# A change to a kernel

A Trainium2 kernel in raw Bass. Each change is traced through the code before it is run; then its result is given, and at the end why.

## The inputs

From the reference program:

~~~python
D_MODEL = 1024
BATCH = 1
SEQ = 512
DEPTH = 2
CTX_LEN = 256
GRID_W = 64
N_EVEN = (DEPTH + 1) // 2
N_ODD = DEPTH // 2
N_MOD = 9
D_FF = 2816
NORM_EPS = 1e-6
NEG_INF = -1e30
ROPE_BASE = 10000.0
NA_HEADS = 8
NA_HD = 64
NA_WIN_H = 8
NA_WIN_W = 16
NA_QB_W = 16
NA_KB_W = NA_QB_W + NA_WIN_W
NA_PROJ = 3 * NA_HEADS * NA_HD
DN_HEADS = 4
DN_DK = 128
DN_DV = 128
DN_CONV = 5
DN_CHUNK = 64
DN_QKV = DN_HEADS * (2 * DN_DK + DN_DV)
DN_PROJ = DN_QKV + DN_HEADS * DN_DV + 4 * DN_HEADS
EVEN_PROJ = NA_PROJ + DN_PROJ
EVEN_MIX_W = NA_HEADS * NA_HD + DN_HEADS * DN_DV
SWA_HEADS = 16
SWA_KV_HEADS = 4
SWA_HD = 64
SWA_WINDOW = 128
SWA_BLOCK = 128
ODD_PROJ = (SWA_HEADS + 2 * SWA_KV_HEADS) * SWA_HD
ODD_MIX_W = SWA_HEADS * SWA_HD
kernel_name = "hybrid_na_deltanet_swa_prefix_dit"
_drawn_inputs = setup_inputs
def setup_inputs(seed: int = 0) -> dict:
    key = jax.random.key(seed)
    ks = jax.random.split(key, 20)
    f32 = jnp.float32
    def nrm(k, shape, fan_in, gain=1.0):
        return jax.random.normal(k, shape, f32) * (gain * fan_in ** -0.5)
    dt = jnp.exp(jax.random.uniform(ks[14], (N_EVEN, 2, DN_HEADS), f32, math.log(1e-3), math.log(1e-1)))
    return {
        "x": jax.random.normal(ks[0], (BATCH, SEQ, D_MODEL), f32),
        "c": jax.random.normal(ks[1], (BATCH, D_MODEL), f32),
        "ctx": jax.random.normal(ks[2], (BATCH, CTX_LEN, D_MODEL), f32),
        "c_ctx": jax.random.normal(ks[3], (D_MODEL,), f32),
        "ada_w": nrm(ks[4], (DEPTH, D_MODEL, N_MOD * D_MODEL), D_MODEL, 0.5),
        "ada_b": 0.02 * jax.random.normal(ks[5], (DEPTH, N_MOD * D_MODEL), f32),
        "norm_g": 1.0 + 0.02 * jax.random.normal(ks[6], (DEPTH, 3, D_MODEL), f32),
        "ffn_w_up": nrm(ks[7], (DEPTH, 2, D_MODEL, 2 * D_FF), D_MODEL),
        "ffn_w_down": nrm(ks[8], (DEPTH, 2, D_FF, D_MODEL), D_FF),
        "even_w_in": nrm(ks[9], (N_EVEN, D_MODEL, EVEN_PROJ), D_MODEL),
        "even_w_out": nrm(ks[10], (N_EVEN, EVEN_MIX_W, D_MODEL), EVEN_MIX_W),
        "na_rpb": 0.1 * jax.random.normal(ks[11], (N_EVEN, NA_HEADS, 2 * NA_WIN_H - 1, 2 * NA_WIN_W - 1), f32),
        "dn_conv_w": nrm(ks[12], (N_EVEN, DN_CONV, DN_QKV), DN_CONV),
        "dn_a_log": jnp.log(jax.random.uniform(ks[13], (N_EVEN, 2, DN_HEADS), f32, 1.0, 16.0)),
        "dn_dt_bias": dt + jnp.log(-jnp.expm1(-dt)),
        "dn_norm_w": 1.0 + 0.02 * jax.random.normal(ks[15], (N_EVEN, DN_DV), f32),
        "odd_w_in": nrm(ks[16], (N_ODD, D_MODEL, ODD_PROJ), D_MODEL),
        "odd_w_out": nrm(ks[17], (N_ODD, ODD_MIX_W, D_MODEL), ODD_MIX_W),
        "swa_sink": jax.random.normal(ks[18], (N_ODD, SWA_HEADS), f32),
        "final_norm_g": 1.0 + 0.02 * jax.random.normal(ks[19], (D_MODEL,), f32),
    }
def setup_inputs(seed=0):
    import zlib
    import numpy as np
    out = dict(_drawn_inputs(seed))
    spreads = {}
    factors = {'norm_g': 7.243,
     'na_rpb': 23.609,
     'dn_norm_w': 8.0,
     'swa_sink': 8.0,
     'final_norm_g': 8.127}
    for name, (base, spread) in spreads.items():
        noise = np.random.default_rng([zlib.crc32(name.encode()), seed]).standard_normal(out[name].shape)
        drawn = base * np.exp(spread * noise) if base else spread * noise
        out[name] = __import__('jax').numpy.asarray(drawn.astype(out[name].dtype))
    for name, factor in factors.items():
        out[name] = (out[name] * factor).astype(out[name].dtype)
    return out
~~~

## The kernel

This version passes the check below. Parts that the changes do not touch are left out, as marked.

~~~python
import numpy as np
import concourse.bass as bass
from concourse import mybir
from contextlib import ExitStack
D = 1024
T_LAT, T_CTX = 512, 256
T = T_LAT + T_CTX
P = 128
KD = D // P
DEPTH = 2
N_MOD = 9
D_FF = 2816
# ... lines 13 to 16 left out
NA_HEADS, DN_HEADS, SWA_HEADS, SWA_KV = 8, 4, 16, 4
HD = 64
GRID_W, ROWS = 64, T_LAT // 64
NA_PROJ = 3 * NA_HEADS * HD
# ... lines 21 to 28 left out
NEG = -1e30
# ... lines 30 to 38 left out
def ffn_products(layer, f):
    items = []
    j = 0
    for part, n in enumerate(PARTS):
# ... lines 43 to 47 left out
def insert_before(items, match, extra):
    at = next(i for i, x in enumerate(items) if x[:len(match)] == match)
# ... lines 50 to 52 left out
def ada_plan(items):
    plan = {}
    def over(chosen, chunks):
        for c, chunk in enumerate(chunks):
            plan.setdefault(chosen[len(chosen) * c // len(chunks)], []).append(chunk)
    at = [i for i, x in enumerate(items) if x[0] in ("gate", "up", "down") and x[1:3] == (0, 0)][FUSED:]
    n = next(k for k, i in enumerate(at) if items[i][0] == "down")
    over(at[:n], ada_chunks(0, [2]))
    over(at[n:-2], ada_chunks(0, range(3, N_MOD)))
    over([i for i, x in enumerate(items) if x[0] in ("gate", "up", "down") and x[1:3] == (0, 1)][:-2],
# ... lines 63 to 70 left out
    if mixers:
        s += odd_products()
    s += late(5, ffn_products(1, 1)) + [("norm", 6)]
    return s
SCAN = [[4, 5, 0, 1, 2, 3], [5, 4, 3, 2, 1, 0]]
STEPS = T // P
LEVELS = 7
# ... lines 78 to 84 stand in the diff
        late = units[k - PT_LAG:k - PT_LAG + 1] if k >= PT_LAG else []
        items += [("PT", u) for u in late]
        items += [("S", u) for u in units[k:k + 1]]
        items += [("O", u) for u in late]
    return items
def group_of(u):
    return u // 4 if u < 24 else 6 + (u - 24) // 2
def first_of_group(u):
    return u % (4 if u < 24 else 2) == 0
def last_of_group(u):
    return u % (4 if u < 24 else 2) == (3 if u < 24 else 1)
def even_products():
    s = [("proj", 0, w, i) for w in ("dq", "dk", "dv") for i in range(4)] + [("proj", 0, "ab", 0)]
    s = s[:1] + [("norm", 1)] + s[1:]
    s += [("proj", 0, "z", 0), ("abt",)] + [("proj", 0, "z", i) for i in range(1, 4)]
# ... lines 100 to 123 stand in the diff
    s = []
    order = [("proj", 1, w, i) for w, n in (("k", 2), ("q", 8)) for i in range(n)]
    for i, x in enumerate(order):
        s.append(x)
        if i == 0:
            s.append(("norm", 4))
        else:
            s.append(("rope", i - 1))
        if i == 1:
            s += [("proj", 1, "v", 0), ("proj", 1, "v", 1)]
# ... lines 134 to 137 left out
def weight_slots(items):
    out = []
    for x in items:
        if x[0] in ("gate", "up", "out", "proj"):
            out.append((x, KD, 16 if x[2] == "ab" else P))
        elif x[0] == "down":
            out.append((x, PARTS[x[3]], P))
    return out
def build(nc, a, out, items):
# ... lines 147 to 149 left out
    slot_of = {x: n for n, (x, _, _) in enumerate(slots)}
    slot_at = np.concatenate([[0], np.cumsum([P * k * w for _, k, w in slots])]).tolist()
    number = {x: i for i, x in enumerate(items)}
    plan = ada_plan(items)
    ada_order = ada_chunks(0, [0]) + [c for i in sorted(plan) for c in plan[i]]
    ada_no = {c: n for n, c in enumerate(ada_order)}
    term_no = {c[:2]: n for n, c in enumerate([c for c in ada_order[ADA_FIRST:] if c[2] == KD - 1])}
    on_dve = lambda n: 2 * n
    norm_no = {x: i for i, x in enumerate([x for x in items if x[0] == "norm"])}
    glu_no = {x[1:]: i for i, x in enumerate([x for x in items if x[0] == "up"])}
    no = {kind: {x: i for i, x in enumerate([x for x in items if x[0] == kind])} for kind in {x[0] for x in items}}
    conv_no = {x: i for i, x in enumerate([x for x in items if x[0] == "proj" and x[2] in ("dq", "dk", "dv")])}
    stage_no = {x: i for i, x in enumerate([x for x in items if x[0] == "proj" and x[2] in ("z", "nq", "nk", "nv")])}
    odd_no = {x: i for i, x in enumerate([x for x in items if x[0] == "proj" and x[1] == 1])}
    pt_act_no = {x: i + 1 for i, x in enumerate([x for x in items if x[0] == "PT" and not 16 <= x[1] < 24])}
    proj_order = [x for x in items if x[0] == "proj" and x[1] == 0]
    res_no = {x: i for i, x in enumerate([x for x in items if x[0] in RESIDUAL])}
# ... lines 167 to 184 left out
    with ExitStack() as ctx:
        def sb(name, shape, dt=f32):
            return ctx.enter_context(nc.sbuf_tensor(name, shape, dt))
        def sem(name):
            return ctx.enter_context(nc.semaphore(name))
# ... lines 190 to 200 left out
        ident = sb("ident", [P, P])
        eps = sb("eps", [P, 1])
        rows = sb("rows", [P, 40])
# ... lines 204 to 233 left out
        o_acc = db("o_acc", [P, STEPS, 4 * P])
        masks = db("masks", [P, 4 + 2 * LEVELS, P])
        cacc = [db(f"cacc{i}", [P, T]) for i in range(2)]
        n_small = STEPS * 8
        ab, decay, beta, gc, eg, nbe, kdec, egl = (db(n, [P, STEPS, 16 if n == "ab" else 8])
                                               for n in ("ab", "g", "beta", "gc", "eg", "nbe", "kdec", "egl"))
        sp_a, sp_e, ea = db("sp_a", [P, STEPS, 8]), db("sp_e", [P, STEPS, 8]), db("ea", [P, 8])
# ... lines 241 to 244 left out
        nv = vb("nv", [P, 4, T])
# ... lines 246 to 254 left out
        sw_k, sw_vt = ob("sw_k", [P, 2, T]), ob("sw_vt", [P, STEPS, 2 * P])
# ... lines 256 to 266 left out
        dE, dEM, dEQ, dA, dAT, dQS = ([wb(f"{n}{i}", [P, 4, P]) for i in range(4)] for n in ("dE", "dEM", "dEQ", "dA", "dAT", "dQS"))
        guard.close()
        dX, dY, dN, dQK = dEM, dE, dA, dEQ
        dVb, dKd, dVn = dX, dN, dAT
        dS = [cacc[d][:, 0:4 * P].rearrange("p (h e) -> p h e", e=P) for d in range(2)]
        zt = [t[:, 0:4 * P] for t in (std, sumsq, sq[0], sq[1])]
        o_square = [rstd[:, 1 + P * hd:1 + P * hd + P] for hd in range(4)]
        l2_flat = o_acc[:, :, :].rearrange("p t c -> p (t c)")
        l2_sq = [l2_flat[:, T * i:T * i + T] for i in range(2)]
        l2_root, l2_inverse = l2_flat[:, 2 * T:3 * T], l2_flat[:, 3 * T:4 * T]
        m8 = ada_w[2][:, 0:6 * P].rearrange("p (b r c k) -> p b r c k", b=3, r=ROWS, c=4)
        bias_raw = [ada_w[i][:, 0:4 * P].rearrange("p (a r c k) -> p a r c k", a=2, r=ROWS, c=4) for i in range(2)]
        bias_out = [ada_w[i][:, 4 * P:8 * P] for i in range(2)]
# ... lines 280 to 285 stand in the diff
        bias_hbm = nc.dram_tensor("bias_hbm", (3, NA_HEADS, ROWS, 16, ROWS, 32), f32, kind="Internal").ap()
        psum = ctx.enter_context(nc.psum_tensor("psum", [P, 4096], f32))
        x_loaded, c_loaded, const_loaded = [sem(f"x_loaded{i}") for i in range(KD)], sem("c_loaded"), sem("const_loaded")
        c_cols_loaded, terms_loaded = sem("c_cols_loaded"), sem("terms_loaded")
        scale_loaded = [sem(f"scale_loaded{i}") for i in range(KD)]
        c_cols_ready, scale_one_set, start_gain, start_shift = (sem(n) for n in
            "c_cols_ready scale_one_set start_gain start_shift".split())
        start_product_done = sem("start_product_done")
        raw_loaded = [sem(f"raw_loaded{i}") for i in range(RAW_SLOTS)]
        start_loaded = [sem(f"start_loaded{i}") for i in range(ADA_FIRST)]
        ada_loaded = [sem(f"ada_loaded{i}") for i in range(ADA_BUFS)]
        ada_summed = sem("ada_summed")
        ada_biased = sem("ada_biased")
        hi_split, lo_split = sem("hi_split"), sem("lo_split")
        product_done = sem("product_done")
        sc_ready, eps_set = sem("sc_ready"), sem("eps_set")
        mod_ready = sem("mod_ready")
        squared, sq_summed, std_ready, rstd_ready = sem("squared"), sem("sq_summed"), sem("std_ready"), sem("rstd_ready")
        silu_done, glu_done, a_hi, a_lo = sem("silu_done"), sem("glu_done"), sem("a_hi"), sem("a_lo")
        h_updated = sem("h_updated")
        late_hi, late_lo, shift_hi, shift_lo = sem("late_hi"), sem("late_lo"), sem("shift_hi"), sem("shift_lo")
        ones_set, scaled, conv_biased, ab_biased = sem("ones_set"), sem("scaled"), sem("conv_biased"), sem("ab_biased")
        (conv_centre, conv_tap, convolved, staged, l2_squared, l2_std, l2_inv, l2_done, ab_read, gate_chain, gates_ready,
         cum_read, cum_scaled) = (sem(n) for n in
            "conv_centre conv_tap convolved staged l2_squared l2_std l2_inv l2_done ab_read gate_chain gates_ready cum_read cum_scaled".split())
        (dif_done, decay_ready, em_ready, eq_ready, lmat_done, a_ready, at_ready, qk_ready, x1_ready, y1_ready, n_ready, y_ready,
         x_ready, vb_ready, kd_ready, r_ready, qs_ready, vn_ready, s_ready, o_part, o_ready) = (sem("dn_" + n) for n in
            "dif_done decay_ready em_ready eq_ready lmat_done a_ready at_ready qk_ready x1_ready y1_ready n_ready y_ready x_ready vb_ready kd_ready r_ready qs_ready vn_ready s_ready o_part o_ready".split())
# ... lines 314 to 319 stand in the diff
        rpb_loaded, rpb_scaled, rpb_stored, bias_masked, bias_zeroed = (sem(n) for n in
            "rpb_loaded rpb_scaled rpb_stored bias_masked bias_zeroed".split())
        raw_bias_loaded = [sem(f"raw_bias_loaded{i}") for i in range(2)]
        bias_stored = [sem(f"bias_stored{i}") for i in range(2)]
        sink_scaled, sink_set, wmask_loaded = sem("sink_scaled"), sem("sink_set"), sem("wmask_loaded")
        (max_done, neg_max, exp_done, p0_normed, p1_normed, pt_act, pt_dve, inv_done, y_hi, y_lo, v_read, odd_read, rope_mul,
         rope_done) = (sem("at_" + n) for n in
            "max_done neg_max exp_done p0_normed p1_normed pt_act pt_dve inv_done y_hi y_lo v_read odd_read rope_mul rope_done".split())
        abs_done = sem("dn_abs_done")
        spilled_by = [sem(f"spilled_by{i}") for i in range(2)]
        out_ready, out_stored = sem("out_ready"), [sem(f"out_stored{i}") for i in range(2)]
        def work(x):
            return 2 * (x[1] % 2) + x[2]
        def group(x):
            return 2 * x[1] + x[2]
        def released(x):
            kind = x[0]
            n = no[kind][x] + 1
            if x in scaled_no:
                return [(scaled, scaled_no[x] + 1)]
            if kind == "start":
                return [(start_gain, KD)]
            if kind in RESIDUAL:
                return [(h_updated, res_no[x] + 1)]
            if kind == "dnV" and x[1] == LAST:
                return [(vb_ready, n)]
            if kind == "dnK":
                return [(r_ready, group(x) - 1), (qs_ready, group(x) - 1)]
            if kind == "S":
                return [(max_done, 2 * x[1] + 2)]
            if kind == "O":
                return [(y_lo, group_of(x[1]) + 1)]
            if kind == "PT":
# ... lines 353 to 358 stand in the diff
                      "cum": cum_read, "dnA": lmat_done, "dnN": n_ready, "dnY": y_ready, "dnX": x_ready, "dnV": kd_ready,
                      "dnU": vn_ready, "dnO": o_ready, "dny": dny_read, "vt": v_read, "rope": rope_done, "abt": ab_read}[kind], n)]
        place, turn = {}, 0
# ... lines 362 to 368 stand in the diff
                place[x] = (4 + 2 * x[2], 1 if kind == "dnU" or x[:2] == ("dnO", LAST) else 2)
            elif kind == "dny":
                place[x] = (5 + 2 * (DNY.index(x[1]) % 2), 1)
            elif x[:2] == ("vt", 0):
                place[x] = (2 - 2 * (x[2] % 2), 2)
            elif kind == "S":
                place[x] = (0, 4) if x[1] >= 24 else (2 * (x[1] % 2), 2)
            elif kind == "PT":
                place[x] = (4, 3 if x[1] >= 24 else 2 if x[1] < 16 else 1)
            elif kind == "O":
                place[x] = (7 if x[1] >= 24 else 6 + group_of(x[1]) % 2, 1)
            elif kind in ("vt", "start"):
                place[x] = (6 if kind == "start" else 4, 2)
            else:
                place[x] = (2 * (turn % 4), 2)
                turn += x != ("norm", 0)
        tenants, before = {}, {}
        for x in items:
            banks = range(place[x][0], sum(place[x]))
            before[x] = list(dict.fromkeys(tenants[b] for b in banks if b in tenants))
            if x[0] == "O":
                mine = [y for y in before[x] if y[0] == "O" and (y[1] < 24) == (x[1] < 24)]
                if mine:
                    before[x] = [("O", 4 * group_of(x[1]) - 5)] if x[1] < 24 else [("O", 24 + 2 * (group_of(x[1]) - 6) - 3)]
                    before[x] = [y for y in before[x] if first_of_group(x[1]) and y in number and (y[1] < 24) == (x[1] < 24)]
                x = next(("O", u) for u in range(x[1], 56) if last_of_group(u))
            tenants.update({b: x for b in banks})
        def banks_of(x):
            return psum[:, 512 * place[x][0]:512 * sum(place[x])]
        def start_bank(k):
            return banks_of(("start",))[:, 512 * (k % 2):512 * (k % 2) + 2]
        def segs_of(x):
# ... lines 401 to 404 left out
            return [LAT] if x[:2] == ("out", 1) or x[:3] == ("proj", 1, "q") else [LAT, CTX]
        def x_before(*match):
            at = next(i for i, x in enumerate(items) if x[:len(match)] == match)
# ... lines 408 to 469 left out
        def scores(x, a_):
            pair = banks_of(x)
# ... lines 472 to 502 left out
        def per_head(t, tile, d):
            return t[:, tile, 4 * d:4 * d + 4].unsqueeze(2).to_broadcast([P, 4, P])
# ... lines 505 to 523 left out
        U, STRICT, LEVEL = [0, 1], [2, 3], [4, 4 + LEVELS]
        def pair4(pair, half):
            return pair[:, 512 * half:512 * half + 512].rearrange("p (h s) -> p h s", s=P)
        block = ctx.enter_context(nc.Block())
        @block.sync
        def _(sp):
# ... lines 530 to 547 left out
            for dst, src in ((mean_w, "mean_w"), (ones_w, "ones_w"), (ident, "ident"), (dn_w, "dn_w")):
                sp.dma_start(dst[:, :], a[src]).then_inc(const_loaded, 16)
            sp.dma_start(rows[:, :], a["rows"].to_broadcast([P, 40])).then_inc(const_loaded, 16)
# ... lines 551 to 563 left out
                o, i = divmod(n, 4)
                sp.dma_start(ada_w[n % 2][:, 0:4 * P].rearrange("p (a k) -> p a k", a=2),
                             bias_hbm[o, 2 * i:2 * i + 2].rearrange("h r c a k -> (r c) h (a k)")).then_inc(raw_bias_loaded[n % 2], 16)
            def store_bias(n):
                o, i = divmod(n, 4)
                sp.wait_ge(bias_masked, n + 1)
                sp.dma_start(bias_final[o, i], bias_out[n % 2]).then_inc(bias_stored[n % 2], 16)
# ... lines 571 to 576 stand in the diff
                for w in range(2):
                    sp.dma_start(nqk[:, w, :, cols], scratch[4 + 4 * w:8 + 4 * w, :, cols].rearrange("k p t -> p k t")) \
                        .then_inc(nqk_loaded, 16)
            asked = [ADA_FIRST]
            def load_ada(last):
                upto = ADA_FIRST + sum(len(plan[i]) for i in plan if i <= last)
                for n in range(asked[0], upto):
# ... lines 584 to 586 left out
            for x in items:
                load_ada(number[x] if x[0] == "norm" and norm_no[x] else number[x] - ADA_LAG)
                if x in slot_of:
                    load_raw(slot_of[x] + (RAW_LEAD if x[0] == "proj" and x[1] == 0 else 0))
                if x[0] in ("gate", "up") and x[1:3] == (0, 0) and "dnA" in no:
# ... lines 592 to 597 left out
                    elif windows and x[5] >= 10:
                        if x[5] == 10 and x[0] == "gate":
                            sp.wait_ge(table_made, 16 * 16)
                        for wnd in windows[:8]:
                            window(*wnd)
                        windows = windows[8:]
# ... lines 604 to 609 stand in the diff
                    for q in range(len(zt)):
                        load_z(q)
                if x == ("dnO", LAST - 1, 1):
                    sp.wait_ge(product_done, number[("dnK", LAST - 1, 1)] + 1)
                    for cols in (slice(P, 3 * P), slice(4 * P, 6 * P)):
                        load_nv(cols)
                        load_nqk(cols)
                if x == ("dnV", LAST, 1):
                    sp.wait_ge(product_done, number[x] + 1)
                    for cols in (slice(0, P), slice(3 * P, 4 * P)):
                        load_nv(cols)
                if x == ("dnK", LAST, 1):
                    sp.wait_ge(product_done, number[x] + 1)
                    for cols in (slice(0, P), slice(3 * P, 4 * P)):
                        load_nqk(cols)
                    for q in range(len(zt), STEPS):
                        sp.wait_ge(dny_read, q - len(zt) + 1)
                        load_z(q)
                if x[0] == "proj" and x[1] == 0:
                    k = proj_order.index(x) - 12
                    if k == 0:
                        sp.wait_ge(bias_made, 16 * 3 * ROWS * NA_HEADS)
                        sp.wait_ge(ada_summed, on_dve(ADA_FIRST + sum(len(c) for i, c in plan.items() if i < number[x])))
# ... lines 633 to 646 left out
                if x == ("proj", 1, "k", 0):
                    sp.wait_ge(h_updated, res_no[x_before("proj", 1)] + 1)
# ... lines 649 to 659 left out
        def _(pool):
# ... lines 661 to 664 left out
            def split_up_to(n_slots):
                while done[0] < min(n_slots, len(slots)):
# ... lines 667 to 670 left out
                    nc.gpsimd.tensor_tensor(wl[n % SPLIT_SLOTS][:, 0:k * w], raw[n % RAW_SLOTS][:, 0:k * w],
                                            wh[n % SPLIT_SLOTS][:, 0:k * w].bitcast(f32), ALU.subtract).then_inc(lo_split, 1)
# ... lines 673 to 676 left out
            for x in items:
# ... lines 678 to 682 left out
                if x[0] == "dnA":
# ... lines 684 to 687 left out
                    nc.gpsimd.tensor_tensor(dEM[b][:, :, :], dE[b][:, :, :], over_heads(STRICT[d]), ALU.mult).then_inc(em_ready, 1)
                    nc.gpsimd.tensor_tensor(dEQ[b][:, :, :], dE[b][:, :, :], over_heads(U[d]), ALU.mult).then_inc(eq_ready, 1)
# ... lines 690 to 715 left out
                if x[0] == "S":
                    u = x[1]
                    if u >= 24:
# ... lines 719 to 725 left out
                        nc.gpsimd.tensor_copy(prob_o[u % PROBS][:, :, 0:1], sink8[:, 2 * t:2 * t + 2].unsqueeze(2)).then_inc(sink_set, 1)
# ... lines 727 to 731 left out
        def _(act):
            done = [0]
            def split_up_to(n_slots):
                while done[0] < min(n_slots, len(slots)):
# ... lines 736 to 738 left out
                    if n >= SPLIT_SLOTS:
                        act.wait_ge(product_done, number[slots[n - SPLIT_SLOTS][0]] + 1)
# ... lines 741 to 762 left out
            def y_high(x):
                u = x[1]
                act.wait_ge(product_done, number[x] + 1)
# ... lines 766 to 789 left out
            def conv_silu(c):
                if 0 <= c < 12:
                    act.wait_ge(conv_tap, 4 * c + 4)
                    nc.scalar.activation(dqkv[:, c // 4, c % 4, :], cacc[c % 2][:, :], ACT.Silu).then_inc(convolved, 1)
# ... lines 794 to 865 left out
            def gates():
# ... lines 867 to 872 left out
                nc.scalar.activation(ea[:, :], rows[:, 0:8], ACT.Exp).then_inc(gate_chain, 1)
                nc.scalar.activation(beta[:, :, :], ab[:, :, 8:16], ACT.Sigmoid).then_inc(gate_chain, 1)
            act.dma_start(c_cols[:, :, :], a["c_cols"]).then_inc(c_cols_loaded, 16)
            act.dma_start(cb[:, :, :].rearrange("p v k -> p (v k)"), a["cs"].to_broadcast([P, 2 * D])).then_inc(c_loaded, 16)
# ... lines 877 to 891 left out
            for x in items:
# ... lines 893 to 910 left out
                elif x[0] == "l2":
# ... lines 912 to 915 left out
                    nc.scalar.activation(l2_root, banks_of(x)[:, 0:T], ACT.Sqrt, bias=eps[:, :]).then_inc(l2_std, 1)
                elif x[0] == "cum":
# ... lines 918 to 921 left out
                    act.wait_ge(cum_scaled, 2)
                    nc.scalar.activation(kdec[:, :, :], kdec[:, :, :], ACT.Exp).then_inc(cum_scaled, 1)
                elif x[0] == "dnA":
                    d, n, b = x[2], group(x), work(x)
                    act.wait_ge(dif_done, n + 1)
                    nc.scalar.activation(dE[b][:, :, :], dE[b][:, :, :], ACT.Abs).then_inc(abs_done, 1)
                    act.wait_ge(abs_done, n + 1)
                    nc.scalar.activation(dE[b][:, :, :], dE[b][:, :, :], ACT.Exp, scale=-1.0).then_inc(decay_ready, 1)
                elif x[0] == "dnT":
                    act.wait_ge(product_done, i + 1)
                    nc.scalar.activation(dAT[work(x)][:, :, :], pair4(banks_of(x), 0), ACT.Copy).then_inc(at_ready, 1)
                elif x[0] == "dnY":
                    act.wait_ge(product_done, i + 1)
                    nc.scalar.activation(dY[work(x)][:, :, :], pair4(banks_of(x), 0), ACT.Copy).then_inc(y_ready, 1)
# ... lines 936 to 942 left out
                elif x[0] == "dnU":
                    act.wait_ge(product_done, i + 1)
                    nc.scalar.activation(dVn[work(x)][:, :, :], pair4(banks_of(x), 0), ACT.Copy).then_inc(vn_ready, 1)
                elif x[0] == "vt":
                    act.wait_ge(product_done, i + 1)
                    if x[1] == 0:
                        g = x[2]
                        act.wait_ge(o_ready, 2 * STEPS)
                        tiles = slice(2 * g, min(2 * g + 2, V_TILES))
                        w = 512 * (tiles.stop - tiles.start)
                        nc.scalar.activation(v_tile[:, tiles, :].rearrange("p c f -> p (c f)"), banks_of(x)[:, 0:w], ACT.Copy).then_inc(v_read, 1)
                    else:
                        nc.scalar.activation(sw_vt[:, 3 * x[2]:3 * x[2] + 3, :].rearrange("p c f -> p (c f)"),
                                             banks_of(x)[:, 0:6 * P], ACT.Copy).then_inc(v_read, 1)
# ... lines 957 to 982 left out
                if x[0] in ("proj", "l2") and l2_after(x) is not None:
                    j = l2_after(x)
                    act.wait_ge(convolved, 12)
                    if j >= 2:
                        act.wait_ge(product_done, number[l2_items[j - 2]] + 1)
                    nc.scalar.activation(l2_sq[j % 2], dqkv[:, j // 4, j % 4, :], ACT.Square).then_inc(l2_squared, 1)
                if x == ("dnY", LAST, 1, LEVELS - 1):
                    act.wait_ge(o_ready, 2 * LAST)
                    o_roots(0, DNY_EARLY)
                if x == ("dnO", LAST, 1):
                    act.wait_ge(o_ready, 2 * STEPS)
                    o_roots(DNY_EARLY, STEPS)
                if x in dny_split_at:
                    j = dny_split_at[x]
                    act.wait_ge(product_done, number[("dnO", LAST, 1)] + 1)
# ... lines 998 to 1006 left out
        def _(dve):
# ... lines 1008 to 1035 left out
            def scale_product(x):
                dve.wait_ge(product_done, number[x] + 1)
                if x[0] == "up" and glu_no[x[1:]] >= 2:
                    dve.wait_ge(a_lo, glu_no[x[1:]] - 1)
                if x[0] == "proj" and late_proj[x[1]].index(x) >= 2:
# ... lines 1041 to 1043 left out
                    elif y[2] == "ab":
                        dve.wait_ge(product_done, number[("abt",)] + 1)
# ... lines 1046 to 1076 left out
            def conv_taps(c):
# ... lines 1078 to 1080 left out
                for n, j in enumerate((0, 1, 3, 4)):
# ... lines 1082 to 1084 left out
                    for (lo, hi), t, _ in pieces(proj_order[c]):
                        first, last = lo - min(sh, 0), hi - max(sh, 0)
# ... lines 1087 to 1098 left out
            def split_low(n):
                _, k, w = slots[n]
                dve.wait_ge(hi_split, n + 1)
                nc.vector.tensor_tensor(wl[n % SPLIT_SLOTS][:, 0:k * w], raw[n % RAW_SLOTS][:, 0:k * w],
                                        wh[n % SPLIT_SLOTS][:, 0:k * w].bitcast(f32), ALU.subtract).then_inc(lo_split, 1)
# ... lines 1104 to 1112 left out
            def o_norms(group, first, last):
                dve.wait_ge(o_std, group + 1)
                nc.vector.reciprocal(oss[:, first:last, :], oss[:, first:last, :]).then_inc(o_inv, 1)
                dve.wait_ge(o_inv, group + 1)
                for j in range(first, last):
                    oa = o_acc[:, DNY[j], :].rearrange("p (h e) -> p h e", e=P)
                    nc.vector.tensor_tensor(oa, oa, oss[:, j, :].unsqueeze(2).to_broadcast([P, 4, P]), ALU.mult).then_inc(o_normed, 1)
            def a_matrix(x):
                d, n, tile, b = x[2], group(x), SCAN[x[2]][x[1]], work(x)
                dve.wait_ge(em_ready, n + 1)
                for hd in range(4):
                    ins = nc.vector.scalar_tensor_tensor(out=dA[b][:, hd, :], in0=pair4(banks_of(x), 1)[:, hd, :],
                                                         scalar=beta[:, tile, 4 * d + hd:4 * d + hd + 1],
                                                         in1=dEM[b][:, hd, :], op0=ALU.mult, op1=ALU.mult)
                ins.then_inc(lmat_done, 1)
                dve.wait_ge(lmat_done, n + 1)
                nc.vector.tensor_tensor(dA[b][:, :, :], dA[b][:, :, :], ident[:, :].unsqueeze(1).to_broadcast([P, 4, P]),
                                        ALU.add).then_inc(a_ready, 1)
# ... lines 1131 to 1182 left out
            for x in items:
                i = number[x]
# ... lines 1185 to 1202 left out
                elif x in scaled_no:
                    if x not in put_off:
                        finish_product(x)
                    if x == ("proj", 0, "nv", 1):
                        gates()
                elif x[0] == "abt":
                    dve.wait_ge(product_done, i + 1)
                    nc.vector.tensor_tensor(ab[:, :, :], banks_of(x)[:, 0:96].rearrange("p (t c) -> p t c", c=16),
                                            rows[:, 8:24].unsqueeze(1).to_broadcast([P, STEPS, 16]), ALU.add).then_inc(ab_read, 1)
# ... lines 1212 to 1220 left out
                                                   op0=ALU.mult, op1=ALU.mult).then_inc(l2_done, 1)
                elif x[0] == "cum":
                    dve.wait_ge(cum_read, 1)
                    cols = lambda b: banks_of(x)[:, b:b + 48].rearrange("p (t c) -> p t c", c=8)
                    nc.vector.tensor_copy(gc[:, :, :], cols(0)).then_inc(cum_scaled, 1)
                    dve.wait_ge(cum_scaled, 1)
# ... lines 1227 to 1240 stand in the diff
                    dve.wait_ge(eq_ready, n + 1)
                    nc.vector.tensor_tensor(dQK[b][:, :, :], pair4(banks_of(x), 1), dEQ[b][:, :, :], ALU.mult).then_inc(qk_ready, 1)
                elif x[0] == "dnN":
                    d, k, b = x[2], x[3], work(x)
                    dve.wait_ge(product_done, i + 1)
                    nc.vector.tensor_tensor(dN[b][:, :, :], pair4(banks_of(x), 0), over_heads(LEVEL[d] + k), ALU.mult).then_inc(n_ready, 1)
                elif x[0] == "dnX":
                    dve.wait_ge(product_done, i + 1)
                    nc.vector.tensor_copy(dX[work(x)][:, :, :], pair4(banks_of(x), 0)).then_inc(x_ready, 1)
                elif x[0] == "dnV":
                    d, tile, b = x[2], SCAN[x[2]][x[1]], work(x)
                    dve.wait_ge(product_done, i + 1)
                    nc.vector.tensor_tensor(dVb[b][:, :, :], pair4(banks_of(x), 0), per_head(beta, tile, d), ALU.mult).then_inc(vb_ready, 1)
                    if x[1] < LAST:
                        dve.wait_ge(cum_scaled, 3)
                        nc.vector.tensor_tensor(dKd[b][:, :, :], pair4(banks_of(x), 1), per_head(kdec, tile, d),
                                                ALU.mult).then_inc(kd_ready, 1)
                elif x[0] == "dnK":
                    d, tile, n, b = x[2], SCAN[x[2]][x[1]], group(x), work(x)
# ... lines 1260 to 1262 left out
                    for hd in range(4):
                        ins = nc.vector.scalar_tensor_tensor(out=dVb[b][:, hd, :], in0=pair4(banks_of(x), 0)[:, hd, :],
# ... lines 1265 to 1267 left out
                elif x[0] == "dnO":
                    d, st, tile, n, b = x[2], x[1], SCAN[x[2]][x[1]], group(x), work(x)
                    oa = o_acc[:, tile, :].rearrange("p (h e) -> p h e", e=P)
                    pair = banks_of(x)
                    first = SCAN[1 - d].index(tile) > st or (SCAN[1 - d].index(tile) == st and d == 0)
                    dve.wait_ge(product_done, i + 1)
                    if st == 0:
                        dve.wait_ge(spilled_by[d], 16 * 8)
                        nc.vector.tensor_copy(dS[d][:, :, :], pair4(pair, 1)).then_inc(s_ready, 1)
                        nc.vector.tensor_copy(oa, pair4(pair, 0)).then_inc(o_ready, 1)
                        continue
                    if st < LAST:
                        dve.wait_ge(s_ready, n)
                        for hd in range(4):
                            s_h = dS[d][:, hd, :]
                            ins = nc.vector.scalar_tensor_tensor(out=s_h, in0=s_h, scalar=egl[:, tile, 4 * d + hd:4 * d + hd + 1],
                                                                 in1=pair4(pair, 1)[:, hd, :], op0=ALU.mult, op1=ALU.add)
                        ins.then_inc(s_ready, 1)
                    dve.wait_ge(qs_ready, n - 1)
                    if first:
                        nc.vector.tensor_tensor(oa, pair4(pair, 0), dQS[b][:, :, :], ALU.add).then_inc(o_ready, 1)
                    else:
                        dve.wait_ge(o_ready, n)
                        nc.vector.tensor_tensor(oa, oa, dQS[b][:, :, :], ALU.add).then_inc(o_part, 1)
                        dve.wait_ge(o_part, o_part_no[x] + 1)
                        nc.vector.tensor_tensor(oa, pair4(pair, 0), oa, ALU.add).then_inc(o_ready, 1)
# ... lines 1294 to 1300 left out
                elif x[0] == "rope":
# ... lines 1302 to 1307 left out
                    nc.vector.tensor_tensor(dst, banks_of(x)[:, 0:T_LAT], rope_s[:, :], ALU.mult).then_inc(rope_mul, 1)
# ... lines 1309 to 1311 left out
                elif x[0] == "S":
# ... lines 1313 to 1320 left out
                    if u == 24:
                        dve.wait_ge(wmask_loaded, 48)
                        nc.vector.tensor_scalar(sink8[:, :], rows[:, 24:40], float(HD) ** 0.5, None, ALU.mult).then_inc(sink_scaled, 1)
# ... lines 1324 to 1331 left out
                elif x[0] == "PT":
# ... lines 1333 to 1335 left out
                    nc.vector.tensor_copy(probT(u)[:, 0:n, :], banks_of(x)[:, 0:n * P].rearrange("p (c q) -> p c q", q=P)) \
# ... lines 1337 to 1339 left out
                elif x[0] == "O" and last_of_group(x[1]):
# ... lines 1341 to 1344 left out
                    for k in range(dst.shape[1]):
                        ins = nc.vector.tensor_tensor(dst[:, k], src[:, k], hi[:, k].bitcast(f32), ALU.subtract)
                    ins.then_inc(y_lo, 1)
                elif x[0] in RESIDUAL:
# ... lines 1349 to 1353 left out
                    for v, (lo, hi) in enumerate(segs_of(x)):
                        ins = nc.vector.scalar_tensor_tensor(out=h[:, k, lo:hi], in0=banks_of(x)[:, lo:hi],
                                                             scalar=mod[:, x[1], gate_term(x), k, v:v + 1],
                                                             in1=h[:, k, lo:hi], op0=ALU.mult, op1=ALU.add)
                    ins.then_inc(h_updated, 1)
                    if x in squares:
                        m, q = squares[x]
                        if q:
                            add_square(m, q - 1)
                        if norm_items[m][1] in late_no:
# ... lines 1364 to 1371 stand in the diff
                    o_norms(1, DNY_EARLY, STEPS)
                if x in dny_split_at:
                    j = dny_split_at[x]
                    dve.wait_ge(dny_hi, j + 1)
                    nc.vector.tensor_tensor(ul[:, 4:8, u_tile(DNY[j])], y_tile(DNY[j]), uh[:, 4:8, u_tile(DNY[j])].bitcast(f32),
                                            ALU.subtract).then_inc(dny_lo, 1)
# ... lines 1378 to 1382 left out
        def _(pe):
            def dense_step(x, k, xh, xl):
                n, pair = slot_of[x], banks_of(x)
                K, w = slots[n][1:]
                for wt, xt, first, last in ((wh, xh, k == 0, False), (wh, xl, False, False), (wl, xh, False, k == K - 1)):
                    for lo, hi, cols in moving(x):
                        ins = nc.tensor.matmul(pair[0:w, lo:hi], wt[n % SPLIT_SLOTS][:, k * w:(k + 1) * w],
                                               xt[:, k, cols], start=first, stop=last)
# ... lines 1391 to 1412 left out
            for x in items:
                i = number[x]
                pair = banks_of(x)
# ... lines 1416 to 1436 left out
                elif x[0] == "norm":
# ... lines 1438 to 1440 left out
                    for lo, hi in segs_of(x):
                        ins = nc.tensor.matmul(pair[:, lo:hi], mean_w[:, :], sumsq[:, lo:hi], start=True, stop=True)
                    ins.then_inc(product_done, 1)
                elif x[0] == "abt":
                    pe.wait_ge(ab_biased, 1)
                    t_ab = out_tile(("proj", 0, "ab", 0))
                    for t in range(STEPS):
                        ins = nc.tensor.transpose(pair[:, 16 * t:16 * t + 16], t_ab[0:16, u_cols(P * t, P * t + P)], ident[0:16, 0:16])
                    ins.then_inc(product_done, 1)
                elif x in slot_of:
                    m = u_source(x)
                    ready = None
                    if x[0] in ("gate", "up", "proj") and fresh_norm[0] != m:
# ... lines 1454 to 1456 left out
                    if x[0] == "down" and x[4] == 0:
                        first = glu_no[next(y for y in items if y[0] == "up" and y[1:4] == x[1:4])[1:]]
                        ready = lambda k: pe.wait_ge(a_lo, first + k + 1)
                    if x[0] == "out" and x[2] == 0:
                        pe.wait_ge(y_lo, 6 if x[1] == 0 else 22)
                        pe.wait_ge(dny_lo, STEPS)
                    src = a_of(x) if x[0] == "down" else u_of(x)
                    dense(x, *src, ready=ready).then_inc(product_done, 1)
                elif x[0] == "l2":
                    j = no["l2"][x]
                    pe.wait_ge(l2_squared, j + 1)
                    for lo, hi in (LAT, CTX):
                        ins = nc.tensor.matmul(pair[:, lo:hi], ones_w[:, :], l2_sq[j % 2][:, lo:hi], start=True, stop=True)
                    ins.then_inc(product_done, 1)
                elif x[0] == "cum":
                    pe.wait_ge(gates_ready, 1)
                    pe.wait_ge(masks_loaded, 16)
                    cols = lambda b: pair[:, b:b + 48].rearrange("p (t c) -> p t c", c=8)
                    for d in range(2):
                        nc.tensor.matmul(cols(0)[:, :, 4 * d:4 * d + 4], masks[:, U[d], :], decay[:, :, 4 * d:4 * d + 4],
# ... lines 1477 to 1489 stand in the diff
                    for hd in range(4):
                        ins = nc.tensor.matmul(pair4(pair, 1)[:, hd, :], kT[:, hd, :], kT[:, hd, :], start=True, stop=True)
                    ins.then_inc(product_done, 1)
                elif x[0] == "dnT":
                    d, tile, b = x[2], SCAN[x[2]][x[1]], work(x)
                    for hd in range(4):
                        nc.tensor.matmul(pair4(pair, 1)[:, hd, :], dqkv[:, 1, hd, P * tile:P * tile + P],
                                         dqkv[:, 0, hd, P * tile:P * tile + P], start=True, stop=True)
                    pe.wait_ge(a_ready, group(x) + 1)
                    for hd in range(4):
                        ins = nc.tensor.transpose(pair4(pair, 0)[:, hd, :], dA[b][:, hd, :], ident[:, :])
                    ins.then_inc(product_done, 1)
                elif x[0] == "dnN":
                    d, k, n, b = x[2], x[3], group(x), work(x)
# ... lines 1504 to 1506 left out
                    else:
                        pe.wait_ge(x_ready, no["dnX"][("dnX", x[1], d, k - 1)] + 1)
                    for hd in range(4):
                        ins = nc.tensor.matmul(pair4(pair, 0)[:, hd, :], dAT[b][:, hd, :], dX[b][:, hd, :], start=True, stop=True)
                    ins.then_inc(product_done, 1)
                elif x[0] == "dnY":
                    d, k, n, b = x[2], x[3], group(x), work(x)
                    pe.wait_ge(n_ready, no["dnN"][("dnN",) + x[1:]] + 1)
                    if k == 1:
                        pe.wait_ge(y1_ready, n + 1)
                    for hd in range(4):
                        ins = nc.tensor.matmul(pair4(pair, 0)[:, hd, :], dN[b][:, hd, :], dY[b][:, hd, :], start=True, stop=True)
                    ins.then_inc(product_done, 1)
                elif x[0] == "dnX":
                    b = work(x)
                    pe.wait_ge(y_ready, no["dnY"][("dnY",) + x[1:]] + 1)
                    for hd in range(4):
                        ins = nc.tensor.transpose(pair4(pair, 0)[:, hd, :], dY[b][:, hd, :], ident[:, :])
                    ins.then_inc(product_done, 1)
                elif x[0] == "dnV":
                    tile = SCAN[x[2]][x[1]]
                    for w, half in ((2, 0), (1, 1))[:1 if x[1] == LAST else 2]:
                        for hd in range(4):
                            ins = nc.tensor.transpose(pair4(pair, half)[:, hd, :], dqkv[:, w, hd, P * tile:P * tile + P], ident[:, :])
                    ins.then_inc(product_done, 1)
                elif x[0] == "dnK":
                    d, tile, n, b = x[2], SCAN[x[2]][x[1]], group(x), work(x)
# ... lines 1534 to 1539 left out
                elif x[0] == "dnU":
# ... lines 1541 to 1544 left out
                    pe.wait_ge(y_ready, no["dnY"][("dnY", x[1], d, LEVELS - 1)] + 1)
# ... lines 1546 to 1565 left out
                elif x[0] == "vt":
                    if x[1] == 0:
                        pe.wait_ge(nv_loaded, 16 * 4)
                        for m in range(2 * x[2], min(2 * x[2] + 2, V_TILES)):
                            first = 64 * m if m < 7 else T_LAT + P * (m - 7)
# ... lines 1571 to 1573 left out
                    else:
                        pe.wait_ge(odd_read, odd_no[("proj", 1, "v", 1)] + 1)
# ... lines 1576 to 1633 left out
def mixer_weight(x, inputs):
    if x[0] == "proj" and x[1] == 0:
        w, i = inputs["even_w_in"][0], x[3]
        first = {"nq": 0, "nk": 512, "nv": 1024, "dq": NA_PROJ, "dk": NA_PROJ + 512, "dv": NA_PROJ + 1024,
                 "z": NA_PROJ + DN_QKV, "ab": NA_PROJ + DN_QKV + DN_HEADS * P}[x[2]]
        return w[:, first + P * i:first + (16 if x[2] == "ab" else P * i + P)]
    if x[0] == "proj":
# ... lines 1641 to 1643 left out
        first = SWA_HEADS * HD + (0 if x[2] == "k" else SWA_KV * HD)
# ... lines 1645 to 1650 left out
def constants():
# ... lines 1652 to 1657 left out
    for jb in (0, 1, 3):
# ... lines 1659 to 1662 left out
        m8.append(np.tile(np.where(ok, 0.0, NEG * HD ** 0.5), (ROWS, ROWS)))
# ... lines 1664 to 1711 left out
~~~

## The check

Each version is built for the chip and then run in the instruction-level simulator with its race detector on. The run must end, and the outputs must be finite and agree with the reference within bounds. A version can fail by a data race, a semaphore race, a deadlock, NaN or inf, wrong values, a read of memory that it has not written, or a refusal by the build. The simulator fills memory that was never written with NaN and refuses most reads of bytes that still belong to an earlier tile.

## Change 1, to the kernel above

~~~diff
--- before.py
+++ after.py
@@ -78,7 +78,6 @@
 LAST = STEPS - 1
 DNY = [4, 5, 1, 2, 0, 3]
 DNY_EARLY = 4
-LAST_STEP_AT, NEXT_STEP_AT = (1, 2, 3, 4), (6, 7, 11, 13)
 def attention_products(units):
     items = []
     for k in range(len(units) + PT_LAG):
@@ -100,24 +99,24 @@
     norms = [("l2", w, i) for w in ("dq", "dk") for i in range(4)]
     for i, x in enumerate([("proj", 0, w, i) for w in ("nq", "nk", "nv") for i in range(4)]):
         s += [x] + norms[i:i + 1] + ([("cum",)] if x == ("proj", 0, "nv", 2) else [])
+    s += [("rows",)]
     both = lambda kind, *r: [(kind, r[0], d, *r[1:]) for d in range(2)]
-    def step(st):
-        levels = [both("dnN", st, 1), both("dnY", st, 1), both("dnX", st, 1)]
-        for k in range(2, LEVELS):
-            levels += [both("dnN", st, k), both("dnY", st, k)] + ([both("dnX", st, k)] if k < LEVELS - 1 else [])
-        beside = {i: [] for i in range(len(levels))}
-        if st:
-            for i, x in zip(LAST_STEP_AT, both("dnU", st - 1) + both("dnO", st - 1)):
-                beside[i].append(x)
-        if st < LAST:
-            for i, x in zip(NEXT_STEP_AT, both("dnA", st + 1) + both("dnT", st + 1)):
-                beside[i].append(x)
-        return sum((g + beside[i] for i, g in enumerate(levels)), both("dnK", st - 1) if st > 1 else [])
-    s += both("dnA", 0) + both("dnT", 0)
-    for st in range(STEPS):
-        s += step(st) + both("dnV", st)
+    def step(st, scan):
+        gaps = [both("dnT", st)]
+        for k in range(1, LEVELS):
+            gaps += [both("dnN", st, k), both("dnY", st, k)] + ([both("dnX", st, k)] if k < LEVELS - 1 else [])
+        out = both("dnA", st) + scan[:2]
+        scan = scan[2:]
+        for i, g in enumerate(gaps):
+            out += g
+            out += scan[len(scan) * i // 9:len(scan) * (i + 1) // 9] if i < 9 else []
+        return out
+    s += step(0, [])
+    for st in range(LAST):
+        s += both("dnV", st)
+        s += step(st + 1, (both("dnK", st) if st else []) + both("dnU", st) + both("dnO", st))
     dny = [("dny", t) for t in DNY]
-    s += both("dnK", LAST) + both("dnU", LAST) + dny[0:2] + both("dnO", LAST) + dny[2:DNY_EARLY]
+    s += both("dnV", LAST) + both("dnK", LAST) + both("dnU", LAST) + dny[0:2] + both("dnO", LAST) + dny[2:DNY_EARLY]
     s += [("vt", 0, g) for g in range(5)] + dny[DNY_EARLY:] + attention_products(list(range(24)))
     return s + [("out", 0, i) for i in range(KD)]
 def odd_products():
@@ -280,6 +279,8 @@
         bias = [ada_w[i][:, :].rearrange("p (a k) -> p a k", a=2) for i in range(3)]
         wmask = [ada_w[i][:, 0:w] for i, w in enumerate((4 * P, 5 * P, 4 * P))]
         scratch = nc.dram_tensor("spill", (16, P, T), f32, kind="Internal").ap()
+        gc_rows = cacc[0][:, 4 * P:5 * P]
+        rows_hbm = nc.dram_tensor("rows_hbm", (STEPS * 8, P), f32, kind="Internal").ap()
         toeplitz = nc.dram_tensor("toeplitz", (16, NA_HEADS, 15, 48), f32, kind="Internal").ap()
         rpb8 = nc.dram_tensor("rpb8", (NA_HEADS, 15, 63), f32, kind="Internal").ap()
         bias_final = nc.dram_tensor("bias_final", (3, 4, P, 4 * P), f32, kind="Internal").ap()
@@ -314,6 +315,7 @@
         (o_summed, o_std, o_inv, o_normed, dny_read, dny_hi, dny_lo) = (sem("dn_" + n) for n in
             "o_summed o_std o_inv o_normed y_read y_hi y_lo".split())
         z_loaded = [sem(f"z_loaded{j}") for j in range(len(zt))]
+        rows_ready, rows_stored, rows_loaded = sem("rows_ready"), sem("rows_stored"), [sem(f"rows_loaded{d}") for d in range(2)]
         masks_loaded, table_made, bias_made, nv_loaded, nqk_loaded, m8_loaded, rope_loaded = (sem(n) for n in
             "masks_loaded table_made bias_made nv_loaded nqk_loaded m8_loaded rope_loaded".split())
         bias_loaded = [sem(f"bias_loaded{i}") for i in range(3)]
@@ -353,6 +355,8 @@
                 return [(pt_dve, n)] + ([(pt_act, pt_act_no[x])] if x in pt_act_no else [])
             if kind == "cum":
                 return [(cum_read, 2)]
+            if kind == "rows":
+                return [(rows_ready, 1)]
             if kind == "dnT":
                 return [(at_ready, n), (qk_ready, n)]
             return [({"norm": std_ready, "l2": l2_std,
@@ -362,7 +366,7 @@
         for x in items:
             kind = x[0]
             if kind in ("dnA", "dnT"):
-                place[x] = (4 + 2 * x[2], 2)
+                place[x] = (2 * x[2], 2)
             elif kind in ("dnN", "dnX", "dnY"):
                 place[x] = (2 * x[2] + (kind == "dnY"), 1)
             elif kind in ("dnV", "dnK", "dnU", "dnO"):
@@ -571,6 +575,10 @@
             def load_z(j):
                 sp.dma_start(zt[j % len(zt)].rearrange("p (k q) -> p k q", q=P),
                              scratch[0:4, :, P * DNY[j]:P * DNY[j] + P].rearrange("k p q -> p k q")).then_inc(z_loaded[j % len(zt)], 16)
+            def load_rows(st, d):
+                first = 8 * SCAN[d][st] + 4 * d
+                sp.dma_start(dE[2 * (st % 2) + d][:, :, :], rows_hbm[first:first + 4, :].unsqueeze(0).to_broadcast([P, 4, P])) \
+                    .then_inc(rows_loaded[d], 16)
             def load_nv(cols):
                 sp.dma_start(nv[:, :, cols], scratch[12:16, :, cols].rearrange("k p t -> p k t")).then_inc(nv_loaded, 16)
             def load_nqk(cols):
@@ -604,6 +612,16 @@
                 if x == ("proj", 0, "dq", 0):
                     sp.wait_ge(h_updated, KD * len(PARTS))
                     sp.dma_start(masks[:, :, :], a["masks"]).then_inc(masks_loaded, 16)
+                if x == ("rows",):
+                    sp.wait_ge(rows_ready, 1)
+                    sp.dma_start(rows_hbm, gc_rows[0:STEPS * 8, :]).then_inc(rows_stored, 16)
+                    sp.wait_ge(rows_stored, 16)
+                    sp.wait_ge(product_done, number[("proj", 0, "nv", 3)] + 1)
+                    for d in range(2):
+                        load_rows(1, d)
+                if x[0] == "dnU" and x[1] + 2 < STEPS:
+                    sp.wait_ge(product_done, number[x] + 1)
+                    load_rows(x[1] + 2, x[2])
                 if x == ("dnV", 0, 0):
                     for half in range(2):
                         sp.wait_ge(spilled_by[half], 16 * 8)
@@ -1227,14 +1245,19 @@
                     nc.vector.tensor_tensor(kdec[:, :, :], cols(48), gc[:, :, :], ALU.subtract).then_inc(cum_scaled, 1)
                     nc.vector.scalar_tensor_tensor(out=nbe[:, :, :], in0=beta[:, :, :], scalar=-1.0, in1=eg[:, :, :],
                                                    op0=ALU.mult, op1=ALU.mult).then_inc(cum_read, 1)
+                elif x[0] == "rows":
+                    dve.wait_ge(product_done, i + 1)
+                    nc.vector.tensor_copy(gc_rows[0:STEPS * 8, :], banks_of(x)[0:STEPS * 8, 0:P]).then_inc(rows_ready, 1)
                 elif x[0] == "dnA":
                     d, n, tile, b = x[2], group(x), SCAN[x[2]][x[1]], work(x)
                     dve.wait_ge(product_done, i + 1)
-                    nc.vector.tensor_tensor(dE[b][:, :, :], pair4(banks_of(x), 0), per_head(gc, tile, d),
-                                            ALU.subtract).then_inc(dif_done, 1)
-                    if n == 1:
+                    if x[1]:
+                        dve.wait_ge(rows_loaded[d], 16 * x[1])
+                    nc.vector.tensor_tensor(dE[b][:, :, :], dE[b][:, :, :] if x[1] else pair4(banks_of(x), 0),
+                                            per_head(gc, tile, d), ALU.subtract).then_inc(dif_done, 1)
+                    if d == 1:
                         for y in range(2):
-                            a_matrix(("dnA", 0, y))
+                            a_matrix(("dnA", x[1], y))
                 elif x[0] == "dnT":
                     d, n, b = x[2], group(x), work(x)
                     dve.wait_ge(product_done, i + 1)
@@ -1364,8 +1387,6 @@
                             late_low(norm_items[m], q)
                         if q == KD - 1:
                             add_square(m, q)
-                if x[0] == "dnX" and x[2] == 1 and x[1] < LAST and x[3] in (3, 4):
-                    a_matrix(("dnA", x[1] + 1, x[3] - 3))
                 if x == ("dnK", LAST, 1):
                     o_norms(0, 0, DNY_EARLY)
                 if x == ("dnO", LAST, 1):
@@ -1477,13 +1498,17 @@
                                          start=True, stop=True)
                     nc.tensor.matmul(pair[:, 48:96], ones_w[:, :], decay[:, :, :].rearrange("p t c -> p (t c)"),
                                      start=True, stop=True).then_inc(product_done, 1)
+                elif x[0] == "rows":
+                    pe.wait_ge(cum_scaled, 1)
+                    nc.tensor.transpose(pair[0:STEPS * 8, 0:P], gc[:, :, :].rearrange("p t c -> p (t c)"), ident[:, :]) \
+                        .then_inc(product_done, 1)
                 elif x[0] == "dnA":
                     d, tile, b = x[2], SCAN[x[2]][x[1]], work(x)
                     if x[1] == 0:
                         pe.wait_ge(l2_done, 8)
                         pe.wait_ge(cum_read, 2)
                     kT = dqkv[:, 1, :, P * tile:P * tile + P]
-                    for hd in range(4):
+                    for hd in range(0 if x[1] else 4):
                         c = 4 * d + hd
                         nc.tensor.matmul(pair4(pair, 0)[:, hd, :], decay[:, tile, c:c + 1].to_broadcast([P, P]), masks[:, U[d], :],
                                          start=True, stop=True)
~~~

### Trace

1. The hunks, in order.
- Constants: `LAST_STEP_AT, NEXT_STEP_AT` removed.
- `even_products`: adds `("rows",)` after `nv,3`. Step st+1's dnA/dnT no longer run inside step st, and dnK/dnU/dnO of st are spread through step st+1.
- Buffers: `gc_rows = cacc[0][:, 4P:5P]` (columns 512 to 639), and DRAM `rows_hbm` (48, 128).
- Semaphores: `rows_ready`, `rows_stored`, `rows_loaded[0..1]`.
- `released`: "rows" gives `rows_ready` 1.
- `place`: dnA/dnT move from banks 4+2d to 2d, two banks each.
- SP: `load_rows` writes `dE[2*(st%2)+d]`; it is called at "rows" for step 1 and at dnU(st) for st+2.
- DVE: copies the rows out of PSUM. dnA subtracts from dE in place for st>0, and both `a_matrix` calls follow d==1. The old calls under dnX go.
- PE: a transpose of `gc` at "rows"; the decay matmuls run only in step 0.

2. Values of the rows path. `gc` is [128, 6, 8], flattened to [128, 48], so the transpose output is [48, 128] in fp32. Row 8*tile+4d+hd holds the cumulative gate of that tile and head. `first = 8*SCAN[d][st] + 4*d` picks four of them: for st=1, d=1, SCAN[1][1]=4, so rows 36 to 39. The last is st=5, d=1, tile 0, rows 4 to 7. The broadcast gives dE[p, hd, s] = gc at s, which the old matmul of `decay` with `masks[:, U[d], :]` made. The subtraction of `per_head(gc, tile, d)` is unchanged. The values agree.

3. Legality. The transpose writes columns 0 to 127 of one bank, in fp32. DVE reads PSUM and writes SBUF; the DMAs touch only SBUF and DRAM. The Trainium skill's PSUM page bars DMA from PSUM, and the path goes through `gc_rows`, so it holds. PE waits `cum_scaled` ≥ 1, which is the `gc` copy itself. Closed.

4. Does `rows_hbm` get read before it is written? SP waits `rows_ready` 1, stores, then `sp.wait_ge(rows_stored, 16)`, then loads. The full 16 arrives before the first load. Closed.

5. PSUM banks. "rows" falls to the general `turn` branch with two banks, and `released` names `rows_ready` for the next tenant. dnA(st+1) takes banks 2d and 2d+1 after dnX/dnN/dnY of step st, which the tenant table records. dnT follows dnA through `lmat_done`. dnU(0,d) takes banks 4+2d after dnV(0,d), released by `kd_ready`. No unlisted tenant appears.

6. Reuse of the work buffers. dE is also dY. dnU(st) is the last printed PE reader of `dY[work]`, and SP waits `product_done` for dnU(st,d) before `load_rows(st+2, d)` writes that same index, 2*(st%2)+d. Matmuls complete in order, per the Trainium skill's TensorE page. For dA/dKd and dEQ/dQK, dnO(st) precedes dnA(st+2) on PE, and DVE's dnA waits that product. For st=1, SP also waits for `nv,3`. What shares the space of dE lies in left-out lines.

7. Deadlock around the moved `a_matrix`. At dnA(st,1) DVE waits `em_ready` 2*st+1 and then 2*st+2, with each `dif_done` already raised. ACT does Abs and Exp at dnA, Pool makes dEM. The printed parts of that path need nothing later from DVE. PE's dnT waits `a_ready`, then dnN follows. No cycle is visible.

8. Who used `cacc[0]` columns 512 to 639 before `gc_rows`? First, the convolution: `conv_silu` reads `cacc[c % 2][:, :]`. ACT waits `convolved` 12 before the first l2 square, PE waits `l2_squared`, and the l2 items precede "rows" on PE. DVE waits the rows product. That reader is closed.

9. Is there a second user? At dnO step 0, DVE runs `dve.wait_ge(spilled_by[d], 16 * 8)` immediately before `nc.vector.tensor_copy(dS[d]...`, and `dS[d]` is `cacc[d][:, 0:4 * P]`. A wait indexed by d in front of a write to `cacc[d]` shows that `cacc[d]` is the source of half d's spills. `stage_no` counts z, nq, nk and nv: 16 items, eight per half, which is 16*8. The store lines themselves are left out; alternation by parity is inferred from `spilled_by[half]`, giving `nv,2` (number 14) to half 0 and `nv,3` to half 1.

10. Does the spill reach columns 512 to 639? `scratch` is (16, P, T) and later loads read `slice(4 * P, 6 * P)` of the nq/nk/nv entries. So the spilled row is 768 wide and includes `gc_rows`' columns.

11. Does anything order the last half-0 spill before `gc_rows`? The writer is
`dve.wait_ge(product_done, i + 1)` then `tensor_copy(gc_rows[0:STEPS * 8, :], ...)`.
The rows product waits `cum_scaled` 1 and its bank tenants. `cum_scaled` comes from gates, `gc` and the cum product; it carries no DMA completion. The staging of `nv,3` uses the other half, so its reuse could only concern `spilled_by[1]`. The first printed DVE wait for `spilled_by[0]` at 128 is in dnO step 0, after "rows". SP's waits at `dnV(0,0)` also come later and do not hold DVE.

12. Could the queue order cover it? DVE and this DMA are ordered here only by a semaphore. The Trainium skill's DMA page gives the full completion increment as the ordering a kernel has. The matmuls of `nv,3` give the spill time to finish, but that is timing. Thus DVE's write of partitions 0 to 47, columns 512 to 639, is unordered with the spill DMA's read: a write-after-read race that could corrupt a context part of nv in `scratch`.

13. A further look at `rows_loaded[d]`. Step 1's load is issued at "rows", and step 2's after dnU(0,d). In `step(1, dnU+dnO)` the list starts `dnA(1), dnA(1), dnU(0), dnU(0)`, before dnT(1). dnU(0) needs `y_ready`, its vb and its banks, none of which prints a dependence on DVE's `wait_ge(rows_loaded[d], 16)` at dnA(1,d). So loads 1 and 2 may share the semaphore in flight, and the wait at 16 can be met by a mixture. The DMA page warns of exactly two DMAs in flight on one semaphore.

14. Later steps of the same semaphore. For st ≥ 1, `scan[:2]` is dnK, and the remaining four items enter at 4*i//9. The first dnU comes after gap 2, behind dnT(st+1). dnT waits `a_ready`, which is past both `rows_loaded` waits. Those steps close; only st=0 is open.

15. Weighing. Arithmetic, banks and dE reuse hold in the printed lines. Two ordering gaps remain. The write to `gc_rows` over the spill source comes first, at "rows", with no path from `spilled_by[0]`. The shared `rows_loaded` increments come a whole step later. The forecast is a data race on `cacc[0]`, with a semaphore race as the next possibility. The hidden spill lines are the main uncertainty.

Verdict before the run: it fails with a data race (chance of passing: 13 in 100).

### Result

The version failed with a data race.

~~~text
RaceCondition: Single-core race (core 0)
WRITE(cacc0) without proper synchronization with prior op READ(cacc0) that updates spilled_by0 to 128, but this WRITE only waited on spilled_by0 >= 112. The prior op is SDMA packets on HWDGE queue of Activation (qActDynamicHW) engines 0,1,2,3,4,5,6,7,8,9,10,11,12,13,14,15 (#18 on engine 0).
Prior Instruction I-3539 : ACT DMACopy wait:S[staged]>=15 out=[dt.float32@spill_set+1376256:[[768, 128], [1, 768]]] in=[dt.float32@cacc0_set:[[768, 128], [1, 768]]] queue=qActDynamicHW mode=Copy oob_is_err=True cce_op=AluOpType.bypass single_packet=False ant_dge_precooked=True  update:S[spilled_by0]+=16
Current Instruction I-6954 : DVE TensorCopy wait:S[product_done]>=111 out=[dt.float32@cacc0_set+512:[[768, 48], [1, 128]]] in=[dt.float32@psum_set:[[4096, 48], [1, 128]]]  update:S[rows_ready]++1
~~~

## Trying a fix

Steps 9 to 12 found it: the Activation queue's spill I-3539 may still be reading `cacc0` while I-6954 writes `gc_rows`, ordered only by `spilled_by0` ≥ 112. DVE needs 128 before that copy. Step 13's shared `rows_loaded[d]` needs an SP wait before the next load.

~~~diff
--- before.py
+++ after.py
@@ -622,4 +622,5 @@
                 if x[0] == "dnU" and x[1] + 2 < STEPS:
                     sp.wait_ge(product_done, number[x] + 1)
+                    sp.wait_ge(rows_loaded[x[2]], 16 * (x[1] + 1))
                     load_rows(x[1] + 2, x[2])
                 if x == ("dnV", 0, 0):
@@ -1248,4 +1249,5 @@
                 elif x[0] == "rows":
                     dve.wait_ge(product_done, i + 1)
+                    dve.wait_ge(spilled_by[0], 16 * 8)
                     nc.vector.tensor_copy(gc_rows[0:STEPS * 8, :], banks_of(x)[0:STEPS * 8, 0:P]).then_inc(rows_ready, 1)
                 elif x[0] == "dnA":
~~~

At 128 all eight half-0 spills have landed, so the copy follows their reads; the last of them ran before the copy in the failing run, so no new cycle is expected. The SP wait of 16*(st+1) counts loads 1 to st+1, all issued already, so each later increment follows those counted. Left-out tenants of `dE` could still show a race with `load_rows(1, d)`; that is the main doubt. Chance of passing: 76 in 100.

The patched version passed the check.

The pass confirms that both waits build and that no deadlock follows; it was not run on a chip. The patch cures the fault: DVE now follows the last half-0 spill. The `rows_loaded` hunk was not tested alone, so it is not proven to be needed; for dnU of step 1 on, step 14's order already covers it. No other place to mend shows in the printed code.

## Why change 1 failed

The rule behind the message is that an engine's write to bytes that a DMA reads must come after that DMA's completion, which a wait for its full completion count shows, the engine's own or one on another engine that it follows. Before the change, the next printed DVE write of `cacc[0]` after the staging was dnO step 0, behind `dve.wait_ge(spilled_by[d], 16 * 8)`.

A chip has no other ordering there either, so a late store could spill gate rows in place of nv context values (not run).

The trace in hindsight. The forecast was right; steps 8 to 12 decided it. Steps 9 and 11 rested partly on left-out store lines, and the message confirms what they inferred about the half and the last store.

One clause of step 11 is too wide: `cum_scaled` does carry a DMA completion, since PE's cum product waits `pe.wait_ge(masks_loaded, 16)`. That DMA is not the spill, so the conclusion stands. Step 15's "no path from `spilled_by[0]`" is too wide as well: the message shows the write ordered after a count of 112, which is seven of the eight half-0 spills, and only the eighth was not covered.

The suspicion of step 13 was not shown by a run, because the failing run stopped at the spill. Its order holds in the printed lines: in step 1 dnU(0) follows dnA(1) with no printed dependence on DVE's `rows_loaded` wait, though part of dnU's PE lines are left out. In the patched version SP waits for the earlier load's full count before it issues the next, so later increments are ordered after those that DVE counts.

To carry over. When a change places a new buffer in a reused tile, list the earlier DMAs that read or write those bytes and check that the new writer is ordered, by its own wait or through another engine's, after the full completion count of each; a later writer's wait does not cover an earlier write.
